# A change to a kernel

A Trainium2 kernel in raw Bass. Each change is traced through the code before it is run; then its result is given, and at the end why.

## The inputs

From the reference program:

~~~python
D_MODEL = 1024
BATCH = 1
SEQ = 512
DEPTH = 2
HEAD_DIM = 64
N_Q_A = 16
N_KV_A = 2
GROUP_A = N_Q_A // N_KV_A
WINDOW = 128
BLOCK = 128
N_H_B = 16
ROT_DIM = HEAD_DIM // 4
ROPE_THETA = 500000.0
D_FF = -(-8 * D_MODEL // (3 * 256)) * 256
N_MIXERS = 2
N_A = (DEPTH + 1) // 2
N_B = DEPTH // 2
QKV_A = (N_Q_A + 2 * N_KV_A) * HEAD_DIM
QKV_B = 3 * N_H_B * HEAD_DIM
EPS = 1e-6
DEPTH_2 = 1
D_CONV = D_MODEL
CONV_A_WIDTH = 3
EXPAND = 2
D_INNER = EXPAND * D_MODEL
N_HEADS = D_INNER // HEAD_DIM
N_GROUPS = 4
D_STATE = 128
SSD_CONV_WIDTH = 4
CHUNK = 128
D_XBC = D_INNER + 2 * N_GROUPS * D_STATE
D_FF_2 = 2816
FFN_CONV_WIDTH = 3
N_IN = 2 * D_MODEL + 3 * D_CONV + D_INNER + D_XBC + N_HEADS
EPS_2 = 1e-5
DT_MIN = 1e-3
DT_MAX = 1e-1
_drawn_inputs = setup_inputs
def setup_inputs(seed=0):
    out = dict(first_inputs(seed))
    for name, value in second_inputs(seed + 1).items():
        if name != "x":
            out[name + "_2"] = value
    return out
def setup_inputs(seed=0):
    import zlib
    import numpy as np
    out = dict(_drawn_inputs(seed))
    spreads = {}
    factors = {'ada_b': 2.677,
     'norm1_g': 3.039,
     'q_norm_a': 8.0,
     'k_norm_a': 8.0,
     'sinks_a': 6.577,
     'norm_mix_w_2': 2.67,
     'ssd_conv_b_2': 16.14,
     'd_skip_2': 200.0,
     'ssd_norm_w_2': 115.284,
     'norm_ffn_w_2': 19.622,
     'ffn_conv_b_2': 27.287,
     'final_norm_w_2': 21.705}
    for name, (base, spread) in spreads.items():
        noise = np.random.default_rng([zlib.crc32(name.encode()), seed]).standard_normal(out[name].shape)
        drawn = base * np.exp(spread * noise) if base else spread * noise
        out[name] = __import__('jax').numpy.asarray(drawn.astype(out[name].dtype))
    for name, factor in factors.items():
        out[name] = (out[name] * factor).astype(out[name].dtype)
    return out
~~~

## The kernel

This version passes the check below. Parts that the changes do not touch are left out, as marked.

~~~python
from collections import deque
from contextlib import ExitStack
from typing import NamedTuple
import numpy as np
import concourse.bass as bass
from concourse import mybir
F = mybir.dt.float32
R = mybir.dt.float32r
I32 = mybir.dt.int32
ACT = mybir.ActivationFunctionType
ALU = mybir.AluOpType
P = 128
S = 512
D = 1024
KD = D // P
# ... lines 16 to 24 left out
LOWER = 3
# ... lines 26 to 86 left out
class Score:
    def __init__(self):
        self.ticks, self.blocks, self.held, self.kept, self.due = [], [], [], [], []
    def tick(self, *t):
        self.ticks.append(t)
# ... lines 92 to 103 left out
    def cut(self, u, steps=LOWER):
# ... lines 105 to 124 left out
            self.product("mm", Step(u, b, k, k == K - 1, tile, src(k), rows, frees and m == len(outs) - 1))
            if k == K - 1:
                (evac or (lambda t: self.tick("evac", t)))(tile)
# ... lines 128 to 134 left out
    def rows(self, src, half):
# ... lines 136 to 139 left out
                self.product("mr", Step(u, b, k, k == KD - 1, tile, src(k), t))
# ... lines 141 to 143 left out
                    self.tick("evac", tile)
# ... lines 145 to 164 left out
def score():
    s = Score()
    tick, gemm = s.tick, s.gemm
# ... lines 168 to 172 left out
    def mods():
        for j in range(2, 12):
            for k in range(KD):
                if k == 3 and j in (3, 6):
                    column_sums(j - 1)
                tick("fma", 8 * j + k)
# ... lines 179 to 182 left out
    def stats(sid, d, last):
        tick("sq", sid, d, last)
    def rstd(sid):
        tick("total", sid)
        tick("scaled", sid)
        tick("pow", sid)
    def norm(n, sums=()):
        first, second = sums or (None, None)
        tick("modsum", first) if sums else tick("warm", 1)
        rstd(n)
        if sums:
            tick("modrows", first)
            tick("modsum", second)
            tick("modrows", second)
        else:
            tick("warm", 1)
        tick("spread", n)
        if sums:
            tick("modturn", first)
            tick("modturn", second)
        else:
            tick("warm", 1)
        for k in range(KD):
            tick("norm", n, k)
            if k == 2 and s.kept:
                s.cut(s.kept.pop())
        for js in sums:
            tick("modadd", js)
    def h(n):
        return lambda k: ("h", n, k)
    def squares_of(n):
# ... lines 214 to 219 stand in the diff
    def unnormed_first(n, outs):
        m = len(outs)
        tiles = []
        k = 0
        for i, _ in enumerate(gemm(lambda k: ("r", n, k), KD, outs, evac=tiles.append, frees=True)):
            if i == 8:
                rstd(n)
            if i == 14:
                tick("spread", n)
                tick("factor", n)
            if i >= 15 and i >= m * (k + 1) + 1:
                tick("norm", n, k)
                k += 1
        for k in range(k, KD):
            tick("norm", n, k)
        for i, tile in enumerate(tiles):
            s.soon(1 + 4 * i, "rescale", n, tile)
            s.soon(2 + 4 * i, "evac", tile)
# ... lines 238 to 240 left out
    def quarter_rows(q, ks=range(KD)):
        for k in ks:
            tick("pre", q, k)
        if 7 in ks:
            tick("rows", q)
    def quarter_norm(q):
        tick("premod", q)
        for k in (2 * q, 2 * q + 1):
            tick("norm", 0, k)
    tick("warm", 18, 172)
    for d in range(KD):
        stats(0, d, d == KD - 1)
    tick("angles")
    rstd(0)
    tick("sine")
# ... lines 256 to 291 left out
        tick("evac", tile)
# ... lines 293 to 424 left out
        tick("evac", tile)
# ... lines 426 to 451 left out
    def ssd(g):
# ... lines 453 to 471 left out
        for j in range(4):
# ... lines 473 to 476 left out
            if j < 2:
                tick("decay", g, 6 + j)
                tick("masked", g, 4 + 2 * j)
            yield 1
    def seg(g):
# ... lines 482 to 487 left out
        else:
            for i in range(4):
                tick("fetch", i)
            yield from gemm(w_in, KD, [("w_in", P * i, ("ga", i)) for i in range(4)], "m", evac=lambda tile: s.later(2, "evac", tile))
# ... lines 492 to 495 left out
    def gates():
        for i in range(4, 8):
            tick("fetch", i)
        yield from gemm(w_in, KD, [("w_in", P * i, ("ga", i)) for i in range(4, 8)], evac=lambda tile: s.later(2, "evac", tile))
# ... lines 500 to 502 left out
    run(woven(gates(), some(late, 1), 12))
    run(late)
    for d in (0, 4):
        run(gemm(lambda k: ("gy", k), 16, [("w_s_out", P * i, ("merge", i)) for i in range(d, d + 4)]))
    project(lambda k: ("m", k), KD, "w_o", 6, 5)
    ffn(2, 5)
    tick("warm", 1)
# ... lines 510 to 517 stand in the diff
    def __init__(self, sem, by=1):
        self.sem, self.by, self.n, self.at = sem, by, 0, {}
    def up(self, *keys):
        self.n += self.by
        for key in keys:
            self.at[key] = self.n
        return self.sem, self.by
class Dry:
# ... lines 526 to 533 left out
    def wait_ge(self, signal, key):
        if isinstance(self.e, Dry):
            return
        value = signal.at[key]
        if self.seen.get(id(signal), 0) < value:
            self.seen[id(signal)] = value
            self.e.wait_ge(signal.sem, value)
def program(nc, ctx, io, ticks):
    def signal(name, by=1):
        return Signal(ctx.enter_context(nc.semaphore(name)), by)
    d_in, d_pos, d_out = signal("d_in", 16), signal("d_pos", 16), signal("d_out", 16)
# ... lines 545 to 553 left out
    t_mm, t_mod, t_norm, t_att, t_stick, t_ssd = (signal(f"t_{n}") for n in ("mm", "mod", "norm", "att", "stick", "ssd"))
    a_cut, a_half, a_ev, a_sq, a_att, a_stick, a_ssd = (
        signal(f"a_{n}") for n in ("cut", "half", "ev", "sq", "att", "stick", "ssd"))
    v_cut, v_half, v_ev, v_mod, v_norm, v_res, v_att, v_stick, v_ssd, v_conv = (
        signal(f"v_{n}") for n in ("cut", "half", "ev", "mod", "norm", "res", "att", "stick", "ssd", "conv"))
    p_sum, p_pow, p_rope, p_ssd = (signal(f"p_{n}") for n in ("sum", "pow", "rope", "ssd"))
# ... lines 560 to 568 left out
    X = alloc("X", [P, KD, S])
# ... lines 570 to 596 left out
    def W(name, a=0, n=1):
        o, _ = VEC[name]
        return vec[:, o + a:o + a + n]
# ... lines 600 to 605 left out
    def quarter(c):
        return slice(c * P, c * P + P)
    def halfp(h):
        return slice(64 * h, 64 * h + 64)
    ident = C("ident")
    stat = {sid: (cols(4), cols(4)) for sid in [*range(7), *(("g", g) for g in range(4))]}
# ... lines 612 to 653 left out
    ROW = [slot(i) for i in (7, 8)]
# ... lines 655 to 662 left out
    SGM = [slot(i) for i in (33, 34, 35, 41, 42, 43)]
    EX = [slot(i) for i in (36, 37, 38, 44, 45, 46)]
    U2 = [slot(i) for i in (29, 6)]
    ZT = [slot(3), C("late", 0, S)]
    FACTOR = slot(30)
# ... lines 668 to 685 left out
    def bank(key):
        return psum[bank_of.get(key, 0)]
# ... lines 688 to 690 left out
    def xkey(rp, d):
        return ("x", rp, d)
    after = {1: 0, 2: 2, 3: 3, 4: 5, 5: 6, 6: 8}
# ... lines 694 to 704 left out
    def tensor(e):
        w = Waits(e)
        free = deque((i, None, None) for i in range(8))
        def take(key):
            i, sig, by = free.popleft()
            if sig is not None:
                w.wait_ge(sig, by)
            bank_of[key] = i
            return psum[i]
# ... lines 714 to 716 left out
        def mm(s):
# ... lines 718 to 731 left out
        def mr(s):
# ... lines 733 to 751 left out
        def evac(tile):
# ... lines 753 to 756 left out
        def modsum(js):
            b = take(("mod", js))
            for n, j in enumerate(js):
                w.wait_ge(v_mod, ("fma", 8 * j + 7))
# ... lines 761 to 766 left out
        def modturn(js):
            b = take(("columns", js))
            n = slice(0, 64 * len(js))
            w.wait_ge(a_att, ("modrows", js))
# ... lines 771 to 774 left out
        def pre(q, k):
# ... lines 776 to 780 left out
            if k == 7:
                i.then_inc(*t_mod.up(("pre", q)))
        def premod(q):
            b = bank(("pre", q))
            w.wait_ge(d_in, "vec")
            w.wait_ge(a_att, ("rows", q))
            for d in (2, 3, 0, 1):
                i = e.matmul(b[:, d:d + 1], modrow[q % 2][:, quarter(d)], C("one"), start=True, stop=True, skip_group_check=True)
            i.then_inc(*t_mod.up(("premod", q)))
            give(("pre", q), v_mod, ("quarter", q))
        def total(sid):
            b = take(("stat", sid))
            w.wait_ge(d_in, "vec")
            n = nstat(sid)
            w.wait_ge(v_norm if sid == 0 else p_sum, (sid, n - 1))
            for c in range(4):
                i = e.matmul(b[:, c:c + 1], acc[:, quarter(c)], C("one"), start=c == 0, stop=sid in UNNORMED, skip_group_check=True)
            if sid in UNNORMED:
                i.then_inc(*t_norm.up(("total", sid)))
                give(("stat", sid), v_norm, ("scaled", sid))
                return
            w.wait_ge(a_sq, (sid, n))
            for c in range(4):
                i = e.matmul(b[:, c:c + 1], sq_of(sid, n)[:, quarter(c)], C("one"), start=False, stop=True, skip_group_check=True)
            i.then_inc(*t_norm.up(("total", sid)))
            give(("stat", sid), v_norm, ("scaled", sid))
        def warm(n, width=S):
            b = take("warm")
            w.wait_ge(d_in, "vec")
            for _ in range(n):
                e.matmul(b[:, 0:width], ident, cst[:, 0:width], start=True, stop=True)
            give("warm", None, None)
        def spread(sid):
            r = stat[sid][1]
            b = take(("rstd", sid))
            w.wait_ge(p_pow, sid)
            for c in range(4):
                i = e.transpose(b[:, quarter(c)], r[:, c:c + 1].to_broadcast([P, P]), ident)
            i.then_inc(*t_norm.up(("spread", sid)))
            if sid in UNNORMED:
                give(("rstd", sid), a_sq, ("factor", sid))
            elif not isinstance(sid, int):
                give(("rstd", sid), v_norm, ("gnorm", sid[1], 3))
        def norm(n, k):
            if k == 7 and n not in UNNORMED:
                give(("rstd", n), v_norm, ("norm", n, 7))
        def head_stats(t):
            b = take(("qstat", t))
            w.wait_ge(a_att, ("sq", t))
            for c in range(4):
                i = e.matmul(b[:, 2 * c:2 * c + 2], QSQ[qn(t) % 5][:, quarter(c)], C("heads"), start=c == 0, stop=True, skip_group_check=True)
            i.then_inc(*t_att.up(("qstat", t)))
            give(("qstat", t), v_att, ("qstat", t))
        def turn_halves(t):
            b = take(("rope", t))
# ... lines 836 to 839 left out
        def tables():
            w.wait_ge(a_att, "sin")
            for name, src in (("cos", cosN), ("sin", sinN)):
                b = take((name, "table"))
                for c in range(4):
                    i = e.transpose(b[:, quarter(c)], src[:, quarter(c)], ident)
                i.then_inc(*t_att.up(name))
                give((name, "table"), a_att, name + "T")
        def kspread():
            r = qstat["k"][1]
            b = take("kspread")
            w.wait_ge(p_pow, ("q", "k"))
            for i in range(8):
                c, g = divmod(i, 2)
                m = e.matmul(b[halfp(g), quarter(c)], r[:, i:i + 1].to_broadcast([P, 64]), ident, start=True, stop=True)
            m.then_inc(*t_att.up("kspread"))
            give("kspread", v_att, "kr")
        def vturn():
            b = take("vturn")
            w.wait_ge(a_ev, ("qkv", 9))
            for c in range(4):
                i = e.transpose(b[:, quarter(c)], vraw[:, quarter(c)], ident)
            i.then_inc(*t_att.up("vturn"))
            give("vturn", a_att, "vn")
        def query(t):
# ... lines 865 to 880 left out
        def turned(t, pair):
# ... lines 882 to 891 left out
        def values(t, pair):
# ... lines 893 to 912 left out
        def start(t, i):
# ... lines 914 to 917 left out
            if i == 0:
# ... lines 919 to 921 left out
                for h in range(2):
                    p = halfp(h)
                    e.matmul(b[h][:, 256:384], q[p, quarter(0)], k[p, 0:P], start=True, stop=True).then_inc(*t_stick.up(("z", t, 0, h)))
            else:
                for h in range(2):
                    p = halfp(h)
                    e.matmul(b[h][:, 0:keys(i)], q[p, quarter(i + 1)], k[p, 0:keys(i)], start=True, stop=True).then_inc(
# ... lines 929 to 956 left out
        def dtturn():
# ... lines 958 to 966 left out
            i.then_inc(*t_ssd.up("dtturn"))
            give("dtturn", a_ssd, "nat")
        def dtraw():
            b = take("dtraw")
            w.wait_ge(v_ssd, "wdt")
            for k in range(KD):
                g = slice(32 * (k % 4), 32 * (k % 4) + 32)
                w.wait_ge(v_res, xkey(after[4], k))
# ... lines 975 to 988 left out
        def bturn(g):
            b = take(("bturn", g))
            w.wait_ge(a_ssd, ("x", 16 + g))
            for c in range(4):
                i = e.transpose(b[:, quarter(c)], Bt[:, quarter(c)], ident)
            i.then_inc(*t_ssd.up(("bturn", g)))
            give(("bturn", g), a_ssd, ("bn", g))
        def cb(g):
            b = take(("cb", g))
            w.wait_ge(a_ssd, ("x", 20 + g))
            for c in range(4):
                i = e.matmul(b[:, quarter(c)], Bt[:, quarter(c)], Ct[g % 2][:, quarter(c)], start=True, stop=True)
            i.then_inc(*t_ssd.up(("cb", g)))
            give(("cb", g), v_ssd, ("cb", g))
        def state(g, c):
            b = take(("state", g, c))
            w.wait_ge(a_ssd, ("bn", g))
            w.wait_ge(p_ssd, ("st", g, c))
            e.matmul(b, Bn[:, quarter(c)], STMP[c], start=True, stop=True).then_inc(*t_ssd.up(("state", g, c)))
            give(("state", g, c), v_ssd, ("state", g, c))
        def output(g, j):
            heads = (2 * j, 2 * j + 1)
            y = take(("y", g, j))
            for h in heads:
                w.wait_ge(v_ssd, ("sg", g, h))
            for c in range(4):
                for h in heads:
                    m = e.matmul(y[halfp(h % 2), quarter(c)], XD[c][:, halfp(h)], SGM[(8 * g + h) % 6][:, quarter(c)], start=True, stop=c == 0,
                                 skip_group_check=True)
                if c:
                    w.wait_ge(v_ssd, ("state", g, c - 1))
                    for h in heads:
                        w.wait_ge(p_ssd, ("ex", g, h))
                        m = e.matmul(y[halfp(h % 2), quarter(c)], ST[c - 1][:, halfp(h)], EX[(8 * g + h) % 6][:, quarter(c)], start=False, stop=True,
                                     skip_group_check=True)
            m.then_inc(*t_ssd.up(("y", g, 2 * j), ("y", g, 2 * j + 1)))
            give(("y", g, j), v_ssd, ("y", g, j))
        do = {"mm": mm, "mr": mr, "evac": evac, "modsum": modsum, "modturn": modturn, "pre": pre, "premod": premod, "total": total, "warm": warm, "spread": spread, "norm": norm,
              "tables": tables, "kstat": lambda: head_stats("k"),
              "krope": lambda: turn_halves("k"), "kspread": kspread, "vturn": vturn, "query": query, "scores": scores, "turned": turned,
              "values": values, "start": start, "turn": turn, "gather": gather, "dtraw": dtraw, "dtsum": dtsum, "dtturn": dtturn, "xrow": xrow, "bturn": bturn,
              "cb": cb, "state": state, "output": output}
        for name, *a in ticks:
            if name in do:
                do[name](*a)
    def first_key(i):
        return P if i == 0 else 0
    def qn(t):
        return 0 if t == "k" else t + 1
# ... lines 1038 to 1058 left out
    def scalar(e):
        w = Waits(e)
        def cut(u):
# ... lines 1062 to 1064 left out
            e.activation(whi[:, u % NW, :], raw[:, u % NRAW, :], ACT.Copy).then_inc(*a_cut.up(u))
        def sq(sid, d, last):
            if sid == 0:
                w.wait_ge(d_x[d], "in")
                e.activation(sq_of(0, d), X[:, d, :], ACT.Square).then_inc(*a_sq.up((0, d)))
            else:
                w.wait_ge(v_res, xkey(after[sid], d))
                square(sid, d, X[:, d, :])
        def square(sid, d, src):
            ring = 2 if isinstance(sid, tuple) else 3
            before = {("g", 0): 4}.get(sid, ("g", sid[1] - 1) if isinstance(sid, tuple) else ("g", 3) if sid == 5 else sid - 1)
            if d == 0:
                w.wait_ge(t_norm, ("total", before))
            if d > ring:
                w.wait_ge(p_sum, (sid, d - ring))
            e.activation(sq_of(sid, d), src, ACT.Square).then_inc(*a_sq.up((sid, d)))
        def unnormed(n, k):
            w.wait_ge(v_res, xkey(after[n], k))
            e.activation(h_out[k][0], X[:, k, :], ACT.Copy, scale=norm_gain(n, k)[0]).then_inc(*a_half.up(("r", n, k)))
# ... lines 1084 to 1089 stand in the diff
            w.wait_ge(v_norm, ("t", n, k))
            if n in UNNORMED:
                w.wait_ge(t_mm, ("used", ("r", n, k)))
            if n == 0:
                w.wait_ge(v_mod, ("quarter", k // 2))
            if shift is None:
                e.activation(hi, TN[k % 3], ACT.Copy).then_inc(*a_half.up(("h", n, k)))
            else:
                e.activation(hi, TN[k % 3], ACT.Identity, bias=shift).then_inc(*a_half.up(("h", n, k)))
        def gnorm(g, j):
            key = ("gy", 4 * g + j)
            w.wait_ge(v_norm, ("t", g, j, "g"))
# ... lines 1102 to 1107 left out
            e.activation(operand(key)[0], TN[j % 2], ACT.Copy).then_inc(*a_half.up(key))
        def rows(q):
            w.wait_ge(t_mod, ("pre", q))
            if q >= 2:
                w.wait_ge(t_mod, ("premod", q - 2))
            e.activation(modrow[q % 2], bank(("pre", q)), ACT.Copy).then_inc(*a_att.up(("rows", q)))
        def modrows(js):
            n = slice(0, 64 * len(js))
            w.wait_ge(t_mod, js[-1])
            e.activation(sums_at(js)[n, :], bank(("mod", js))[n, :], ACT.Copy).then_inc(*a_att.up(("modrows", js)))
        def sines():
# ... lines 1119 to 1121 left out
            for out, src in ((cosN, ang2), (sinN, ang)):
                for h in range(2):
                    o = out.rearrange("p (c x) -> p c x", c=4)[:, :, 64 * h:64 * h + 16].rearrange("p c (s r) -> p c s r", s=2)
                    m = e.activation(o, src.rearrange("p (c r) -> p c r", c=4).unsqueeze(2).to_broadcast([P, 4, 2, 8]), ACT.Sin)
            m.then_inc(*a_att.up("sin"))
            e.preload_act_table_set("natural_log_exp_and_others")
        def tables():
            w.wait_ge(t_att, "cos")
            e.activation(cosT, bank(("cos", "table")), ACT.Copy).then_inc(*a_att.up("cosT"))
            w.wait_ge(t_att, "sin")
            e.activation(sinT, bank(("sin", "table")), ACT.Copy, scale=C("sgn")).then_inc(*a_att.up("sinT"))
        def evac(tile):
            kind = tile[0]
            w.wait_ge(t_mm, ("tile", tile))
            if rough(tile):
                w.wait_ge(v_norm, ("rescaled", tile))
            b = bank(tile)
            if kind == "qkv":
                c = tile[1]
                if c == 9:
                    e.activation(vraw, b, ACT.Copy).then_inc(*a_ev.up(tile))
# ... lines 1143 to 1145 left out
                if n == 0:
                    w.wait_ge(t_norm, ("total", 0))
# ... lines 1148 to 1150 left out
                e.activation(QSQ[n % 5], b, ACT.Square).then_inc(*a_att.up(("sq", t)))
                e.activation(QG[n % 5], b, ACT.Copy, scale=W("kg" if c == 8 else "qg")).then_inc(*a_ev.up(tile))
            elif kind == "gate":
# ... lines 1154 to 1158 left out
                else:
                    if f >= 3:
                        w.wait_ge(v_conv, ("f", f - 3))
                    e.activation(U3[f % 3], b, ACT.Copy).then_inc(*a_ev.up(tile))
                    w.wait_ge(v_conv, ("f", f))
                    e.activation(SG[f % 6], SG[f % 6], ACT.Silu, bias=W("fcb", f)).then_inc(*a_ssd.up(("fsilu", f)))
            elif kind == "up":
# ... lines 1166 to 1169 left out
                e.activation(a_out[f % HALF][0], SG[f % 6], ACT.Copy).then_inc(*a_half.up(("f", l, f)))
            elif kind == "vr":
                _, half, t = tile
                e.activation(VALS[4 * half + t], b, ACT.Copy).then_inc(*a_ev.up(tile))
            elif kind in "qk":
# ... lines 1175 to 1177 left out
                e.activation(KQ[2 * (t % 3) + (kind == "k")], b, ACT.Copy, scale=0.125 if kind == "q" else 1.0).then_inc(*a_ev.up(tile))
            elif kind == "c":
# ... lines 1180 to 1182 left out
                e.activation(CC[i % 2], b, ACT.Copy).then_inc(*a_ev.up(tile))
            elif kind == "b":
                i = tile[1]
                w.wait_ge(v_ev, tile)
                e.activation(a_out[i][0], CT[i % 2], ACT.Copy).then_inc(*a_half.up(("ya", i)))
            elif kind == "dt":
                dt()
            elif kind == "spill":
# ... lines 1191 to 1193 left out
                e.activation(SPILL[i % 4], b, ACT.Copy).then_inc(*a_ev.up(tile))
            elif kind == "x":
# ... lines 1196 to 1199 left out
                e.activation(U2[n % 2], b, ACT.Copy).then_inc(*a_ev.up(tile))
# ... lines 1201 to 1213 left out
            elif kind == "merge":
                i = tile[1]
                w.wait_ge(v_ssd, ("merged", i))
                e.activation(operand(("m", i))[0], SIG[i], ACT.Copy).then_inc(*a_half.up(("m", i)))
        def exps(t, pair):
# ... lines 1219 to 1230 left out
        def turned(t, pair):
            for i in (2 * pair, 2 * pair + 1):
# ... lines 1233 to 1238 left out
                e.activation(dst, src, ACT.Copy).then_inc(*a_att.up(("p", t, i)))
        def values(t, pair):
            if pair:
# ... lines 1242 to 1244 left out
                e.activation(OT[t % 2], bank(("share", t)), ACT.Copy).then_inc(*a_att.up(("share", t)))
                w.wait_ge(v_att, ("ot", t))
                e.activation(ahi[:, t, :], OT[t % 2], ACT.Copy).then_inc(*a_half.up(("oa", t)))
        def vturn():
            w.wait_ge(t_att, "vturn")
            e.activation(vn, bank("vturn"), ACT.Copy).then_inc(*a_att.up("vn"))
        def start(t, i):
            wd = keys(i)
            for h in range(2):
# ... lines 1254 to 1257 left out
                e.activation(RS[n % 4][:, 0:wd], b[:, 0:wd], ACT.Sigmoid, scale=-1.0).then_inc(*a_stick.up(("r", t, i, h)))
# ... lines 1259 to 1261 left out
        def turn(t, i):
            for h in range(2):
# ... lines 1264 to 1267 left out
                e.activation(AT[h][:, turned_blocks(i), :], bank(("turn", t, i, h))[:, 0:n].rearrange("p (b l) -> p b l", l=P), ACT.Copy).then_inc(
                    *a_stick.up(("turn", t, i, h)))
        def gather(t, i):
            if i == 2:
                w.wait_ge(t_stick, ("o", t))
                e.activation(ahi[:, t, :], bank(("os", t)), ACT.Copy).then_inc(*a_half.up(("ob", t)))
        def dt():
# ... lines 1275 to 1278 left out
            e.activation(dtu[n, :], dtu[n, :], ACT.Exp, scale=-1.0).then_inc(*a_ssd.up("dtexp"))
            e.activation(neg[n, :], W("alog")[n, :], ACT.Exp).then_inc(*a_ssd.up("neg"))
            w.wait_ge(a_ssd, "dtexp")
            e.activation(dtu[n, :], dtu[n, :], ACT.Ln, bias=1.0).then_inc(*a_ssd.up("dtln"))
        def dtturn():
            w.wait_ge(t_ssd, "dtturn")
            e.activation(nat[:, 0:384], bank("dtturn")[:, 0:384], ACT.Copy).then_inc(*a_ssd.up("nat"))
# ... lines 1286 to 1293 left out
        def xsilu(i):
            w.wait_ge(v_conv, ("xb", i))
            e.activation(xtile(i), xtile(i), ACT.Silu, bias=W("scb", i)).then_inc(*a_ssd.up(("x", i)))
        def bturn(g):
# ... lines 1298 to 1300 left out
            e.activation(Bn, bank(("bturn", g)), ACT.Copy).then_inc(*a_ssd.up(("bn", g)))
        def decay(g, h):
            n = 8 * g + h
            sg, ex, row = SGM[n % 6], EX[n % 6], ROW[n % 2]
# ... lines 1305 to 1307 left out
            for c in range(4):
                o = P + 32 * c + 8 * g + h
                m = e.activation(sg[:, quarter(c)], row[:, quarter(c)], ACT.Relu, bias=nat[:, o:o + 1], scale=-1.0)
            m.then_inc(*a_ssd.up(("fall", g, h)))
            e.activation(ex[:, P:], row[:, P:], ACT.Exp).then_inc(*a_ssd.up(("ex", g, h)))
            w.wait_ge(a_ssd, ("fall", g, h))
            e.activation(sg, sg, ACT.Exp, scale=-1.0).then_inc(*a_ssd.up(("sg", g, h)))
        w.wait_ge(d_in, "vec")
# ... lines 1316 to 1322 stand in the diff
            if name in do:
                do[name](*a)
    def item(n):
        return n // 6, n % 6 // 2, n % 2
    def xorder(i):
        return 6 * (i // 4) + i % 4 if i < 16 else 6 * (i % 4) + 4 + (i >= 20)
    def xat(n):
        g, j = divmod(n, 6)
        return 4 * g + j if j < 4 else 16 + g + 4 * (j - 4)
    def vector(e):
        w = Waits(e)
        def lower(out, src, hi, key):
# ... lines 1335 to 1339 left out
        def sq(sid, d, last):
            if sid == 0 and 0 < d < 7:
                w.wait_ge(a_sq, (0, d))
                if d > 1:
                    w.wait_ge(v_norm, (0, d - 1))
                e.tensor_tensor(acc, acc, sq_of(0, d), ALU.add).then_inc(*v_norm.up((0, d)))
        def fma(n):
# ... lines 1347 to 1349 left out
            if k == 0:
                w.wait_ge(*((t_mod, j - 2) if 3 < j < 10 else (a_att, "cond")))
                e.tensor_scalar(o, a, cond[:, 0:1], None, ALU.mult).then_inc(*v_mod.up(("fma", n)))
            else:
                w.wait_ge(v_mod, ("fma", n - 1))
                e.scalar_tensor_tensor(o, a, cond[:, k:k + 1], o, ALU.mult, ALU.add).then_inc(*v_mod.up(("fma", n)))
        def premod(q):
            n, b = slice(2 * q, 2 * q + 2), bank(("pre", q))
            w.wait_ge(t_mod, ("premod", q))
            e.tensor_tensor(mod[0, 1][:, n], b[:, 2:4], W("ada_b", 8 + 2 * q, 2), ALU.add).then_inc(*v_mod.up(("scale", q)))
            e.tensor_tensor(mod[0, 0][:, n], b[:, 0:2], W("ada_b", 2 * q, 2), ALU.add).then_inc(*v_mod.up(("quarter", q)))
            w.wait_ge(v_mod, ("scale", q))
            e.scalar_tensor_tensor(gs[0, 1][:, n], mod[0, 1][:, n], 1.0, W("norm1", 2 * q, 2), ALU.add, ALU.mult).then_inc(
# ... lines 1363 to 1366 left out
        def add_bias(js, n, j):
# ... lines 1368 to 1373 left out
            e.tensor_tensor(halves(mod[l, jj]), sums, halves(W("ada_b", 48 * l + 8 * jj, 8)), ALU.add).then_inc(
# ... lines 1375 to 1379 left out
        def scaled(sid):
            scale, eps = stat_eps(sid)
            w.wait_ge(t_norm, ("total", sid))
            e.tensor_scalar(stat[sid][0], bank(("stat", sid))[:, 0:4], scale, eps, ALU.mult, ALU.add).then_inc(*v_norm.up(("scaled", sid)))
        def norm(n, k):
            gain, shift, mg, ms = norm_gain(n, k)
            if n in UNNORMED:
                w.wait_ge(a_sq, ("factor", n))
            else:
                w.wait_ge(t_norm, ("spread", n))
# ... lines 1390 to 1394 left out
            if n:
                w.wait_ge(v_res, xkey(after[n], k))
            if k >= 3:
                w.wait_ge(v_half, ("h", n, k - 3))
            e.scalar_tensor_tensor(TN[k % 3], X[:, k, :], gain, FACTOR if n in UNNORMED else bank(("rstd", n)), ALU.mult, ALU.mult).then_inc(
# ... lines 1400 to 1404 left out
        def unnormed(n, k):
            hi, lo = h_out[k]
            w.wait_ge(v_res, xkey(after[n], k))
            w.wait_ge(a_half, ("r", n, k))
            e.scalar_tensor_tensor(lo, X[:, k, :], norm_gain(n, k)[0], hi.bitcast(F), ALU.mult, ALU.subtract).then_inc(*v_half.up(("r", n, k)))
        def rescale(n, tile):
            b = bank(tile)
            w.wait_ge(t_mm, ("tile", tile))
            w.wait_ge(a_sq, ("factor", n))
            e.tensor_tensor(b, b, FACTOR, ALU.mult).then_inc(*v_norm.up(("rescaled", tile)))
        def norm_lower(n, k):
# ... lines 1416 to 1419 left out
            else:
                w.wait_ge(a_half, ("h", n, k))
                if n == 0:
                    w.wait_ge(v_mod, ("quarter", k // 2))
                e.scalar_tensor_tensor(lo, t, shift, hi.bitcast(F), ALU.add, ALU.subtract).then_inc(*v_half.up(("h", n, k)))
        def gnorm(g, j):
            i = 4 * g + j
            key, t = ("gy", i), TN[j % 2]
            w.wait_ge(t_norm, ("spread", ("g", g)))
            w.wait_ge(v_ssd, ("yz", i))
            e.scalar_tensor_tensor(t, XS[g % 3][j], W("snw", i), bank(("rstd", ("g", g))), ALU.mult, ALU.mult).then_inc(
# ... lines 1431 to 1433 left out
        def final(k):
            w.wait_ge(t_norm, ("spread", 6))
            w.wait_ge(v_res, xkey(8, k))
            e.scalar_tensor_tensor(X[:, k, :], X[:, k, :], W("fin", k), bank(("rstd", 6)), ALU.mult, ALU.mult).then_inc(
                *v_norm.up(("final", k), ("norm", 6, k)))
        def conv(u, t, name, tiles, width, i, key):
            e.tensor_scalar(t, u, W(name, (width - 1) * tiles + i), None, ALU.mult).then_inc(*v_conv.up((key, "tap", 0)))
            for d in range(1, width):
                w.wait_ge(v_conv, (key, "tap", d - 1))
                last = [key] if d == width - 1 else []
                e.scalar_tensor_tensor(t[:, d:], u[:, :S - d], W(name, (width - 1 - d) * tiles + i), t[:, d:], ALU.mult, ALU.add).then_inc(
                    *v_conv.up((key, "tap", d), *last))
        def residual(tile):
            _, rp, d = tile
            b, g = bank(tile), gate_of(rp)
            if rp:
                w.wait_ge(v_res, xkey(rp - 1, d))
            if g is None:
                e.tensor_tensor(X[:, d, :], b, X[:, d, :], ALU.add).then_inc(*v_res.up(xkey(rp, d)))
            else:
                if d == 0:
                    w.wait_ge(v_mod, ("mod", *g))
                e.scalar_tensor_tensor(X[:, d, :], b, mod[g][:, d:d + 1], X[:, d, :], ALU.mult, ALU.add).then_inc(*v_res.up(xkey(rp, d)))
        def evac(tile):
# ... lines 1458 to 1467 left out
            elif kind == "up":
# ... lines 1469 to 1471 left out
                if rough(tile):
                    w.wait_ge(v_norm, ("rescaled", tile))
# ... lines 1474 to 1476 left out
            elif kind == "v":
# ... lines 1478 to 1480 left out
                if rough(tile):
                    w.wait_ge(v_norm, ("rescaled", tile))
# ... lines 1483 to 1488 left out
            elif kind == "b":
# ... lines 1490 to 1492 left out
                if rough(tile):
                    w.wait_ge(v_norm, ("rescaled", tile))
# ... lines 1495 to 1554 left out
        def query(t):
# ... lines 1556 to 1561 left out
        def scores(t, pair):
# ... lines 1563 to 1578 left out
            e.tensor_tensor(by_head(nm, 2), by_head(nm, 2), nsinks[:, 2 * t:2 * t + 2].unsqueeze(1).to_broadcast([P, 2, 2]), ALU.min).then_inc(
                *v_att.up(("nm", t, pair)))
        def exps(t, pair):
# ... lines 1582 to 1584 left out
        def turned(t, pair):
            if pair:
# ... lines 1587 to 1595 left out
                e.tensor_copy(OT[t % 2].rearrange("p (n d) -> p n d", n=8), den.unsqueeze(2).to_broadcast([P, 8, 64])).then_inc(
                    *v_att.up(("inv", t)))
        def values(t, pair):
# ... lines 1599 to 1619 left out
        def turn(t, i):
            for h in range(2):
# ... lines 1622 to 1626 left out
                if i == 0:
                    e.tensor_tensor(AT[h][:, 0:8:4, :], b[:, P:384].rearrange("p (b l) -> p b l", l=P),
                                    C("maskB").unsqueeze(1).to_broadcast([P, 2, P]), ALU.mult).then_inc(*v_stick.up(("diag", t, 0, h)))
                else:
                    e.tensor_tensor(AT[h][:, 4 * i + 4, :], b[:, quarter(i + 1)], C("maskB"), ALU.mult).then_inc(*v_stick.up(("diag", t, i, h)))
# ... lines 1632 to 1634 left out
        def dtgain():
            by_tile = lambda ap: ap.rearrange("p (k m) -> p k m", k=KD)
            w.wait_ge(d_wdt, "in")
            e.tensor_tensor(by_tile(wdt), by_tile(wdt), W("mix", 0, 8).unsqueeze(2).to_broadcast([P, KD, 32]), ALU.mult).then_inc(
                *v_ssd.up("wdt"))
        def dtfold():
            w.wait_ge(t_ssd, "dtraw")
            w.wait_ge(a_sq, ("factor", 4))
            e.tensor_tensor(dtp, bank("dtraw"), FACTOR, ALU.mult).then_inc(*v_ssd.up("dtp"))
        def dt(tile):
# ... lines 1645 to 1647 left out
            e.tensor_scalar(dtv[n, :], b[n, :], W("dtb")[n, :], None, ALU.add).then_inc(*v_ev.up(tile))
# ... lines 1649 to 1654 left out
            for c in range(4):
                e.tensor_tensor_scan(dtac[n, quarter(c)], ones[n, quarter(c)], dtu[n, quarter(c)], 0.0, ALU.mult, ALU.add).then_inc(
                    *v_ssd.up(("scan", c)))
        def dtturn():
# ... lines 1659 to 1671 left out
        def cb(g):
# ... lines 1673 to 1676 left out
            e.tensor_tensor(c4(CB), c4(bank(("cb", g))), C("maskS").unsqueeze(1).to_broadcast([P, 4, P]), ALU.mult).then_inc(*v_ssd.up(("cb", g)))
# ... lines 1678 to 1693 left out
        def output(g, j):
# ... lines 1695 to 1697 left out
            e.scalar_tensor_tensor(x, x, W("skip", 4 * g + j), bank(("y", g, j)), ALU.mult, ALU.add).then_inc(*v_ssd.up(("y", g, j)))
# ... lines 1699 to 1702 left out
        do = {"unnormed": unnormed, "rescale": rescale, "lower": lower_weights, "sq": sq, "fma": fma, "modadd": modadd, "premod": premod, "scaled": scaled, "norm": norm, "gnorm": gnorm, "final": final,
# ... lines 1704 to 1706 left out
              "tables": lambda: e.tensor_scalar(nsinks, W("sinks", 0, 16), -1.0, None, ALU.mult).then_inc(*v_att.up("nsinks"))}
# ... lines 1708 to 1710 left out
    def gpsimd(e):
# ... lines 1712 to 1730 left out
        def angles():
# ... lines 1732 to 1740 left out
        def sine():
# ... lines 1742 to 1744 left out
        def pow_(sid):
            v, r = stat[sid]
            w.wait_ge(v_norm, ("scaled", sid))
            e.tensor_tensor(r, v, C("half", 0, 4), ALU.pow).then_inc(*p_pow.up(sid))
        def head_pow(t):
            v, r = qstat[t]
            w.wait_ge(v_att, ("qstat", t))
            e.tensor_tensor(r, v, C("half", 0, 8), ALU.pow).then_inc(*p_pow.up(("q", t)))
        def add(sid, d):
            if 0 < d < nstat(sid):
                if d == 1:
                    w.wait_ge(a_sq, (sid, 0))
                else:
                    w.wait_ge(p_sum, (sid, d - 1))
                w.wait_ge(a_sq, (sid, d))
                e.tensor_tensor(acc, acc, sq_of(sid, d), ALU.add).then_inc(*p_sum.up((sid, d)))
        def sq(sid, d, last):
            if sid:
                add(sid, d)
        def per_head(ap, c, g):
            o = 32 * c + 8 * g
            return ap[:, o:o + 8].unsqueeze(2).to_broadcast([P, 8, 64])
# ... lines 1767 to 1770 left out
                w.wait_ge(v_ssd, ("xd", g, c))
                w.wait_ge(a_ssd, "dec")
                if g:
                    w.wait_ge(t_ssd, ("state", g - 1, c))
                e.tensor_tensor(h8(STMP[c]), h8(XD[c]), per_head(dec, c, g), ALU.mult).then_inc(*p_ssd.up(("st", g, c)))
        def masked(g, h):
            ex = EX[(8 * g + h) % 6]
# ... lines 1778 to 1784 stand in the diff
                do[name](*a)
    def sync(e):
        w = Waits(e)
        loaded = [0, 16]
        def load():
            u = loaded[0]
            if u < UNITS:
                loaded[0] += 1
                if u >= NRAW:
                    w.wait_ge(v_cut, u - NRAW)
                e.dma_start(raw[:, u % NRAW, :], io["stream"][u]).then_inc(*d_raw[u % NRAW].up(u))
# ... lines 1796 to 1799 left out
        def fma(n):
            while loaded[1] < min(96, n + NADA):
                q = loaded[1]
                loaded[1] += 1
                if q >= 16 + NADA:
                    w.wait_ge(v_mod, ("fma", q - NADA))
                e.dma_start(ada[(q - 16) % NADA], ada_in(q)).then_inc(*d_ada[(q - 16) % NADA].up(q))
        def evac(tile):
# ... lines 1808 to 1811 left out
        def dtturn():
# ... lines 1813 to 1815 left out
            row(0)
        def row(n):
            if n < 32:
                if n >= 2:
                    w.wait_ge(a_ssd, ("ex", *divmod(n - 2, 8)))
                e.dma_start(ROW[n % 2], sums_dram[n:n + 1, :].to_broadcast([P, S])).then_inc(*d_row[n % 2].up(n))
        def fetch(i):
            w.wait_ge(d_ya[i], "out")
            if i < 4:
                w.wait_ge(v_half, ("gy", 4 + i))
            else:
# ... lines 1827 to 1833 stand in the diff
        e.dma_start(vec[:, :], io["vecs"]).then_inc(*d_in.up("vec"))
        e.dma_start(pos[:, :], io["positions"]).then_inc(*d_pos.up("pos"))
        for d in range(KD):
            e.dma_start(X[:, d, :], io["xT"][d * P:(d + 1) * P, :]).then_inc(*d_x[d].up("in"))
        for q in range(4):
            for k in range(KD):
                if (q, k) in ((0, 4), (1, 0), (1, 2), (3, 0)):
                    load()
                parts = io["ada_w"][0, k * P:(k + 1) * P, 0:2 * D].rearrange("p (j c) -> p j c", j=2)
                e.dma_start(early_part(q, k).rearrange("p (j c) -> p j c", j=2), parts[:, :, 256 * q:256 * q + 256]).then_inc(
                    *d_early[q, k].up("in"))
        e.dma_start(cst[:, soon:], io["consts"][:, soon:]).then_inc(*d_late.up("in"))
        fma(13)
        load()
        load()
        fma(16)
# ... lines 1850 to 1860 stand in the diff
               p_pow, p_rope, p_ssd]
    for engine in engines:
        engine(Dry())
    for s in signals:
        s.n = 0
    return engines
def kernel_body(nc, io, blocks):
# ... lines 1868 to 1910 left out
    put("fin", tiles(f["final_norm_w_2"]))
# ... lines 1912 to 1940 left out
~~~

## The check

Each version is built for the chip and then run in the instruction-level simulator with its race detector on. The run must end, and the outputs must be finite and agree with the reference within bounds. A version can fail by a data race, a semaphore race, a deadlock, NaN or inf, wrong values, a read of memory that it has not written, or a refusal by the build. The simulator fills memory that was never written with NaN and refuses most reads of bytes that still belong to an earlier tile.

## Change 1, to the kernel above

~~~diff
--- before.py
+++ after.py
@@ -214,6 +214,8 @@
         def then(tile):
             d = tile[2]
             stats(n, d, d == KD - 1)
+            if n == 6 and d in (4, 5):
+                tick("weighted", d - 4)
             if n in UNNORMED:
                 tick("unnormed", n, d)
         return then
@@ -510,8 +512,9 @@
     rstd(6)
     tick("warm", 1)
     tick("spread", 6)
-    for k in range(KD):
-        tick("final", k)
+    tick("factor", 6)
+    for k in (2, 3, 0, 4, 5, 1, 6, 7):
+        tick("pool_final" if k < 2 else "final", k)
     assert len(s.blocks) == 8 * UNITS and not s.held and not s.due
     return s
 class Signal:
@@ -1084,6 +1087,10 @@
         def factor(n):
             w.wait_ge(t_norm, ("spread", n))
             e.activation(FACTOR, bank(("rstd", n)), ACT.Copy).then_inc(*a_sq.up(("factor", n)))
+        def weighted(k):
+            w.wait_ge(v_res, xkey(8, k))
+            w.wait_ge(a_sq, (6, k))
+            e.activation(X[:, k, :], X[:, k, :], ACT.Copy, scale=W("fin", k)).then_inc(*a_sq.up(("weighted", k)))
         def norm(n, k):
             _, shift, _, _ = norm_gain(n, k)
             hi, _ = h_out[k]
@@ -1316,7 +1323,7 @@
         e.activation(cond, W("c", 0, 8), ACT.Silu)
         w.wait_ge(v_att, "zeros")
         e.activation(condp.rearrange("p (k m) -> p k m", m=32)[:, 0:8, 0:1], W("c", 0, 8).unsqueeze(2), ACT.Silu).then_inc(*a_att.up("cond"))
-        do = {"unnormed": unnormed, "factor": factor, "cut": cut, "sq": sq, "norm": norm, "gnorm": gnorm, "rows": rows, "modrows": modrows, "sines": sines, "tables": tables, "evac": evac, "exps": exps, "turned": turned, "values": values,
+        do = {"unnormed": unnormed, "factor": factor, "weighted": weighted, "cut": cut, "sq": sq, "norm": norm, "gnorm": gnorm, "rows": rows, "modrows": modrows, "sines": sines, "tables": tables, "evac": evac, "exps": exps, "turned": turned, "values": values,
               "vturn": vturn, "start": start, "turn": turn, "gather": gather, "dtturn": dtturn, "gsq": gsq, "xsilu": xsilu, "bturn": bturn,
               "decay": decay}
         for name, *a in ticks:
@@ -1778,7 +1785,11 @@
             w.wait_ge(a_ssd, ("ex", g, h))
             w.wait_ge(a_ssd, ("x", 20 + g))
             e.tensor_tensor(ex[:, P:], ex[:, P:], Ct[g % 2][:, P:], ALU.mult).then_inc(*p_ssd.up(("ex", g, h)))
-        do = {"angles": angles, "sine": sine, "pow": pow_, "kstat": lambda: head_pow("k"), "query": head_pow, "sq": sq,
+        def pool_final(k):
+            w.wait_ge(a_sq, ("weighted", k))
+            w.wait_ge(a_sq, ("factor", 6))
+            e.tensor_tensor(X[:, k, :], X[:, k, :], FACTOR, ALU.mult).then_inc(*p_sum.up(("final", k)))
+        do = {"pool_final": pool_final, "angles": angles, "sine": sine, "pow": pow_, "kstat": lambda: head_pow("k"), "query": head_pow, "sq": sq,
               "gadd": lambda i: add(("g", i // 4), i % 4), "xrow": xrow, "masked": masked}
         for name, *a in ticks:
             if name in do:
@@ -1827,7 +1838,7 @@
                 w.wait_ge(t_ssd, ("y", 3, 7))
             e.dma_start(YA[i], ya_dram[i]).then_inc(*d_ya[i].up("in"))
         def final(k):
-            w.wait_ge(v_norm, ("final", k))
+            w.wait_ge(p_sum if k < 2 else v_norm, ("final", k))
             e.dma_start(io["outT"][k * P:(k + 1) * P, :], X[:, k, :]).then_inc(*d_out.up(k))
         soon = CONST["perm"][0]
         e.dma_start(cst[:, 0:soon], io["consts"][:, 0:soon]).then_inc(*d_in.up("cst"))
@@ -1850,11 +1861,12 @@
         def dtgain():
             w.wait_ge(v_mod, ("fma", 93))
             e.dma_start(wdt, io["wdt"]).then_inc(*d_wdt.up("in"))
-        do = {"dtgain": dtgain, "lower": lambda u: load() if u > 2 else None, "fma": fma, "evac": evac, "dtturn": dtturn, "decay": lambda g, h: row(8 * g + h + 1), "fetch": fetch, "final": final}
+        do = {"dtgain": dtgain, "lower": lambda u: load() if u > 2 else None, "fma": fma, "evac": evac, "dtturn": dtturn, "decay": lambda g, h: row(8 * g + h + 1), "fetch": fetch, "final": final, "pool_final": final}
         for name, *a in ticks:
             if name in do:
                 do[name](*a)
-        w.wait_ge(d_out, KD - 1)
+        for k in (1, 6, 7):
+            w.wait_ge(d_out, k)
     engines = tensor, scalar, vector, gpsimd, sync
     signals = [d_in, d_pos, d_out, *d_x, *d_raw, *d_ada, *d_early.values(), d_late, *d_ya, *d_row, d_sums, d_wdt, t_mm, t_mod, t_norm, t_att, t_stick, t_ssd, a_cut, a_half,
                a_ev, a_sq, a_att, a_stick, a_ssd, v_cut, v_half, v_ev, v_mod, v_norm, v_res, v_att, v_stick, v_ssd, v_conv, p_sum,
~~~

### Trace

1. Hunks in order.
- `then`: after `stats(6, d, ...)` for d = 4 and 5, ticks `weighted` 0 and 1.
- Tail: adds `factor` 6; finals run in the order 2, 3, 0, 4, 5, 1, 6, 7, with 0 and 1 as `pool_final`.
- ScalarE `weighted(k)`: in-place scale of `X[:, k, :]`; waits on v_res and a_sq, raises a_sq.
- ScalarE `do`: the new name.
- GpSimd `pool_final(k)`: `X[:, k, :]` times `FACTOR`; waits on a_sq, raises p_sum.
- Sync `final(k)`: waits on p_sum for k < 2, else v_norm.
- Sync `do` and tail: `pool_final` mapped to `final`; the single wait on d_out becomes waits for keys 1, 6 and 7.

2. `weighted`. Does the in-place write race with a reader of X? For k = 0 the ticks run sq(6,0) to sq(6,4), then weighted 0; then sq(6,5), weighted 1, sq(6,6), sq(6,7). The square reads `X[:, d, :]` and raises a_sq `(6, d)`. `weighted` has `w.wait_ge(v_res, xkey(8, k))` and `w.wait_ge(a_sq, (6, k))`, so both the residual write and the square's read are complete. `add` on GpSimd reads `sq_of`, not X. The other reader would be `unnormed(6, d)`, only if 6 is in UNNORMED; that set is left out, but the old final read `bank(("rstd", 6))` directly. No printed access remains against it.

The operand is legal: `scale=W("fin", k)` is a [P, 1] fp32 column, the form already used with `W("qg")`. `put("fin", ...)` fills it, and `w.wait_ge(d_in, "vec")` precedes the ScalarE ticks.

3. a_sq numbering. Each `up` adds one in ScalarE program order: after (6,4) at value v, weighted 0 is v+1, (6,5) v+2, weighted 1 v+3, (6,6) v+4, (6,7) v+5, factor v+6. All readers use `signal.at[key]`, filled by the dry run, so the shift is followed everywhere. For total(6), the wait on `a_sq (6, n)` still names the right increment. Nothing circular arises, since weighted waits only on things earlier than it.

4. `factor(6)`. It waits on spread 6 and copies `bank(("rstd", 6))` into `FACTOR = slot(30)`. Are older readers of FACTOR finished? Rescale and norm raise v_norm on the Vector engine before scaled 6; spread 6 waits `p_pow 6`, whose instruction waits `v_norm ("scaled", 6)`. That later count includes every earlier rescale and norm. Other tenants of slot 30 are in lines left out; FFN matmuls precede total 6 on the in-order PE, so any operand there has been used. Who writes FACTOR before GpSimd reads it? This copy, under a_sq `("factor", 6)`, waited on in `pool_final`. Closed as far as printed.

5. The bank of rstd 6. Is it read by two engines at once? ScalarE's factor waits only `t_norm ("spread", 6)`. VectorE's `final(2)` waits the same, plus `v_res xkey(8, 2)`, long met, and reads the same `bank(("rstd", 6))`. Neither waits on the other, so both can read the same bank and all four quadrants together. The Trainium skill's PSUM page says ScalarE and VectorE reading one bank and quadrant together raise a collision, reads against reads included. On the chip this is a hazard. Whether the check's detector counts two reads is not shown by any printed line: the bytes are unchanged, and the simulator need not model the port. In the old code only VectorE read this bank. This stays as a possible B.

6. `pool_final`. Operands X and FACTOR are both SBUF, so GpSimd may read them; the output is X in SBUF, fp32. Values: (X * fin) * rstd equals the old product up to rounding. Waits: weighted k then factor 6; for k = 1 the factor wait is already seen. p_sum rises after (6, 1..6): final 0 next, final 1 after that. GpSimd tick order is 0 then 1, and sync waits 0 then 1; both belong to one engine's increments. Does VectorE also touch X[0] or X[1]? `final` now runs for 2, 3, 4, 5, 6, 7 only. X[0] goes residual, square, weighted, pool_final, DMA, each linked by a semaphore. Nothing open here.

7. Sync `final`. `v_norm ("final", k)` increments in order 2, 3, 4, 5, 6, 7; keys 0 and 1 exist only in p_sum, and the choice `k < 2` matches. `("norm", 6, 7)` is still raised by final 7. No KeyError or stuck wait appears.

8. d_out counts. `d_out = signal("d_out", 16)` is one semaphore for all eight stores. In tick order: key 2 = 16, 3 = 32, 0 = 48, 4 = 64, 5 = 80, 1 = 96, 6 = 112, 7 = 128. Before the change the one wait was on key 7, value 128, which only all eight full increments can reach. Now `for k in (1, 6, 7)` emits waits for 96, 112 and 128; `seen` suppresses none as the values rise.

Is 96 tied to fixed increments? All eight DMAs have been issued by sync before the first of these waits. Nothing holds stores 6 and 7 back until 96 has been reached. Their increments can therefore help make up 96 while, say, store 1 is still in flight. The Trainium skill's DMA page states that completion is not FIFO per issuing engine, and that two DMAs in flight on one semaphore let a wait be filled by the later one's increments. The wait for 96 is thus one that different increments can meet; the wait for 112 likewise, with store 7.

Does the last wait cure it? The 128 wait makes the outputs correct, so no bytes are lost; the ambiguity of the two earlier waits is the fault itself. The rest of the printed code gives separate semaphores to loads that are in flight together and waited on individually (`d_x[d]`, `d_early[q, k]`, `d_ya[i]`). On d_in, the printed waits name "vec", the second of its two increments, i.e. the total.

9. Would the program hang? Order on sync: each store waits on an engine whose waits are all earlier; 128 is reached. No deadlock, and the values are as before.

10. Weighing. Data ordering of X and FACTOR holds, and the riskiest new write, `weighted`, is closed by its a_sq wait. Two faults remain. The partial waits at 96 and 112 on shared d_out hold on every schedule, since stores 6 and 7 are always issued first. The read-read bank overlap occurs earlier in time but depends on how two reads are treated. The forecast is a semaphore race on d_out, with some room for a bank conflict, and some for a pass if the detector takes one queue's stores as finishing in order.

Verdict before the run: it fails with a semaphore race (chance of passing: 36 in 100).

### Result

The version failed with a data race.

~~~text
PsumBankConflict: PSUM bank conflict (core 0): DVE READ(pb5) and the earlier Activation READ(pb5) both use PSUM bank 5, partitions 0-31, and nothing orders them: the earlier instruction is Activation instruction #1320 and engine DVE is only synchronized with Activation instructions through #1319.
Prior Instruction I-14794 : ACT Activation wait:S[t_norm]>=22 out=[dt.float32@slab_61_set+15360:[[19968, 128], [1, 512]]] in=[dt.float32@pb5_set:[[512, 128], [1, 512]], 0, 1, 0] func=ActivationFunctionType.Copy  update:S[a_sq]++1
Current Instruction I-18066 : DVE TensorScalarPtr wait:S[v_res]>=67 out=[dt.float32@X_49_set+1024:[[4096, 128], [1, 512]]] in=[dt.float32@X_49_set+1024:[[4096, 128], [1, 512]], dt.float32@vec_51_set+172:[[444, 128], [1, 1]], dt.float32@pb5_set:[[512, 128], [1, 512]]] op0=AluOpType.mult reverse0=False op1=AluOpType.mult reverse1=False apply_transpose=False is_tensor_scalar_addr=False is_scalar_tensor_tensor=True is_tensor_tensor_scan=False negate_second_output=False  update:S[v_norm]++1
~~~

## Trying a fix

Step 5 found it: bank 5 holds rstd 6, Activation #1320 is `factor(6)`, and DVE's `final(2)`, known synchronized only through #1319, reads it unordered. `final` needs `a_sq ("factor", 6)`. Step 8's partial d_out waits (96, 112) become one wait for all 128.

~~~diff
--- before.py
+++ after.py
@@ -1441,4 +1441,5 @@
         def final(k):
             w.wait_ge(t_norm, ("spread", 6))
+            w.wait_ge(a_sq, ("factor", 6))
             w.wait_ge(v_res, xkey(8, k))
             e.scalar_tensor_tensor(X[:, k, :], X[:, k, :], W("fin", k), bank(("rstd", 6)), ALU.mult, ALU.mult).then_inc(
@@ -1866,6 +1867,5 @@
             if name in do:
                 do[name](*a)
-        for k in (1, 6, 7):
-            w.wait_ge(d_out, k)
+        w.wait_ge(d_out, KD - 1)
     engines = tensor, scalar, vector, gpsimd, sync
     signals = [d_in, d_pos, d_out, *d_x, *d_raw, *d_ada, *d_early.values(), d_late, *d_ya, *d_row, d_sums, d_wdt, t_mm, t_mod, t_norm, t_att, t_stick, t_ssd, a_cut, a_half,
~~~

The new wait orders all six VectorE reads of bank 5 after ScalarE's copy. It adds no cycle, because `factor(6)` needs only `spread` 6. Key 7 is the last store issued, so the single d_out wait asks for 128, which all eight stores must supply together. The remaining risk is an earlier tenant of slot 30, in left-out lines, whose use is not ordered before the copy into `FACTOR`; step 4 makes that unlikely. Chance of passing: 88 in 100.

The patched version passed the check.

The pass confirms that, in the check, ordering VectorE's finals behind `factor` closes the conflict; the patched version was not run on a chip. The patch cures the fault and keeps every part of the change but the split store wait. The `d_out` edit ran only together with it, so the need for it is not proven by a run.

## Why change 1 failed

The deciding rule is on the Trainium skill's PSUM page: ScalarE and VectorE must be kept apart on one bank and quadrant, reads included. In the passing kernel `factor` served the UNNORMED norms, whose VectorE `norm` waits for the copy and reads `FACTOR`; the bank of `("rstd", 6)` had VectorE as its one reader. On a chip, overlapping reads raise error 1004 and mostly return wrong data.

The trace in hindsight. Step 5 found the exact pair, then left it as a possibility because "Whether the check's detector counts two reads is not shown by any printed line". The run settles that doubt, and the PSUM page already counted reads against reads.

Step 4 says "Closed as far as printed" after naming only `rescale` and `norm` as older readers of `FACTOR`. It passes over `dtfold`, a printed VectorE reader that raises `v_ssd`; the pass of the patched version shows no race from it in the check.

Step 10 then ranked the `d_out` waits first, as holding on every schedule, though it said itself that the bank overlap comes earlier; the verdict of a semaphore race therefore named the wrong failure. The finals read the bank before any store's completion wait is reached, so the conflict is met first.

Step 8's counts 16 to 128 are right. An increment that a wait does not count is safe when it is ordered after the wait or after the increments that the wait counts. Those of stores 6 and 7 are ordered after neither for the wait at 96, nor that of store 7 for the wait at 112, so step 8's doubt was sound. No run shows whether the check would report it, since the conflict stopped the version. The patched version waits once for 128, which needs all eight stores. The failing version also ends with that wait, so none of its stores could be missed at the end.

To carry over. When a change gives a second engine an access to a PSUM bank and 32-partition quadrant that another engine also accesses, look for semaphore waits that order the two, directly or through a chain; a shared wait on the producer does not, and read against read counts as a collision.
